# A change to a kernel

A Trainium2 kernel in Tile. Each change is traced through the code before it is run; then its result is given, and at the end why.

## The inputs

From the reference program:

~~~python
D_MODEL = 2048
BATCH = 1
SEQ = 1024
DEPTH = 1
D_MIX = D_MODEL
D_A = D_MIX // 2
CHUNK = 128
A_GROUPS = 8
A_GROUP_W = D_A // A_GROUPS
D_B = D_MIX - D_A
HEAD_DIM = 64
N_Q_HEADS = D_B // HEAD_DIM
N_KV_HEADS = 4
Q_PER_KV = N_Q_HEADS // N_KV_HEADS
D_KV = N_KV_HEADS * HEAD_DIM
WINDOW = 128
BLOCK = WINDOW
ROPE_THETA = 10000.0
NORM_EPS = 1e-5
SPLIT_SIZES = (D_A, D_A, D_A, D_B, D_KV, D_KV, D_B)
D_IN = sum(SPLIT_SIZES)
kernel_name = "hymba_gmlp_swa_sink_adaln"
_first_inputs = setup_inputs
_narrow_inputs = setup_inputs
~~~

The reference program's inputs, by name, type and shape:

~~~text
x: float32 [1, 1024, 2048]
c: float32 [1, 2048]
w_ada: float32 [1, 2048, 6144]
b_ada: float32 [1, 6144]
norm_g: float32 [1, 2048]
w_in: float32 [1, 2048, 5632]
ln_v_g: float32 [1, 1024]
ln_v_b: float32 [1, 1024]
w_spatial: float32 [1, 8, 128, 128]
b_spatial: float32 [1, 8, 128]
sinks: float32 [1, 16]
w_out: float32 [1, 2048, 2048]
w_ada_final: float32 [2048, 4096]
b_ada_final: float32 [4096]
final_norm_g: float32 [2048]
~~~

## The kernel

This version passes the check below. Parts that the changes do not touch are left out, as marked.

~~~python
from collections import deque
from contextlib import ExitStack
import numpy as np
import concourse.bass as bass
import concourse.tile as tile
from concourse import mybir
from concourse._compat import with_exitstack
F32 = mybir.dt.float32
F32R = mybir.dt.float32r
AF = mybir.ActivationFunctionType
ALU = mybir.AluOpType
P = 128
D = 2048
S = 1024
KT = D // P
EPS = 1e-5
# ... lines 17 to 32 stand in the diff
    def __init__(self):
        self.big, self.half, self.of = deque(), deque(), {}
    def add(self, bigs):
        for b in bigs:
            pair = b[:, :512], b[:, 512:]
            self.of[id(b)] = b, pair
            for x, y in (pair, pair[::-1]):
                self.of[id(x)] = b, y
            self.big.append(b)
    def drop(self, bigs):
        gone = {id(b) for b in bigs}
        assert gone <= {id(b) for b in self.big}, len(gone - {id(b) for b in self.big})
        self.big = deque(b for b in self.big if id(b) not in gone)
    def al2(self):
        if not self.big:
            raise MemoryError(f"{len(self.half)} halves left")
        return self.big.popleft()
    def al(self):
        if not self.half:
            self.half.extend(self.of[id(self.al2())][1])
        return self.half.popleft()
    def fr(self, t):
        b, other = self.of[id(t)]
        if b is t:
            self.big.append(t)
        elif any(x is other for x in self.half):
            self.half = deque(x for x in self.half if x is not other)
            self.big.append(b)
        else:
            self.half.append(t)
def two(t):
    return t.rearrange("p (a b) -> p a b", a=2)
@with_exitstack
def hybrid_layer(ctx: ExitStack, tc: tile.TileContext, A, out):
    nc = tc.nc
    sp, act, dve, pool, pe = nc.sync, nc.scalar, nc.vector, nc.gpsimd, nc.tensor
    sb = ctx.enter_context(tc.tile_pool(name="sb", bufs=1))
    psum = ctx.enter_context(tc.tile_pool(name="psum", bufs=1, space=bass.MemoryType.PSUM))
    dram = ctx.enter_context(tc.tile_pool(name="dram", bufs=1, space=bass.MemoryType.DRAM))
    def st(shape, name):
        return sb.tile(shape, F32, tag=name, name=name)
    smalls, turn = {}, {}
    def sm(w, tag, bufs=4, p=P):
        i = turn.get(tag, 0)
        turn[tag] = i + 1
        key = (tag, i % bufs)
        if key not in smalls:
            smalls[key] = st([p, w], f"{tag}_s{i}")
        return smalls[key]
    banks8 = {t: [psum.tile([P, 512], F32, tag=f"{t}{i}", name=f"{t}{i}") for i in range(4)] for t in ("mm", "att")}
    sc_bank, pt_bank, pv_bank = banks8["att"][:2], banks8["att"][2], banks8["att"][3]
    cols = st([P, NCOL], "cols")
    ident = st([P, P], "ident")
    mask = st([P, 256], "mask")
    ones = st([P, P], "ones")
# ... lines 88 to 90 left out
    mhalf = st([P, 8], "mhalf")
    scale_c, shift_c, gate_c, scf_c, shf_c = (st([P, KT], n) for n in ("scale_c", "shift_c", "gate_c", "scf_c", "shf_c"))
    corr = st([P, 16], "corr")
    corr2 = st([P, 8], "corr2")
    rx = st([P, 8], "rx")
    arenas = [Arena(), Arena(), Arena()]
    def lend(stack, kind, name, n):
        p = stack.enter_context(tc.tile_pool(name=f"p_{name}", bufs=1, reuse_waits="tile"))
        made = [p.tile([P, 1024], F32, tag=f"{name}{i}", name=f"{name}{i}") for i in range(n)]
        arenas[kind].add(made)
        return made
    def al2(kind=0):
        return arenas[kind].al2()
    def al(kind=0):
        return arenas[kind].al()
    def fr(*ts):
        for t in ts:
            next(a for a in arenas if id(t) in a.of).fr(t)
    def halves(t):
        return next(a for a in arenas if id(t) in a.of).of[id(t)][1]
    both, front, heads = ExitStack(), ExitStack(), ExitStack()
    lend(both, 2, "w", NW)
    lend(both, 1, "r", NR)
    lend(both, 0, "f", NF)
    front_r = lend(front, 1, "fr", NB - NW - NR - NF)
# ... lines 116 to 128 stand in the diff
        return r
    def split_w(src, on_pool=False):
        hi, lo = al(2), al(2)
        act.activation(R(hi), src, AF.Copy)
        (pool if on_pool else dve).tensor_tensor(R(lo), src, hi, op=ALU.subtract)
        return hi, lo
    def mod_col(kind, kt, dst):
        at = C_B + 16 * ADA[kind] + kt
        prev = cols[:, at:at + 1]
        for hf in range(2):
            t = al2()
            sp.dma_start(out=t, in_=A["ada"][ADA[kind], kt][:, hf * 1024:hf * 1024 + 1024])
            o = dst if hf else sm(1, "pc")
            dve.tensor_tensor_reduce(t, t, cb[hf], scale=1.0, scalar=prev, op0=ALU.mult, op1=ALU.add, accum_out=o)
            prev = o
            fr(t)
            yield
# ... lines 146 to 159 stand in the diff
        act.activation(t, bank[:KT, :P], AF.Copy)
        sp.dma_start(out=rows_d[i], in_=t)
    def load_row(i, pc, t):
        src = rows_d[i].rearrange("k p -> (k p)")[pc * 512:pc * 512 + 512]
        sp.dma_start(out=t, in_=src.partition_broadcast(P))
        return t
    def mm3(o, lh, ll, rh, rl, first, last, on=False):
        pe.matmul(o, lhsT=lh, rhs=rh, start=first, stop=False, skip_group_check=on)
        pe.matmul(o, lhsT=lh, rhs=rl, start=False, stop=False, skip_group_check=on)
        pe.matmul(o, lhsT=ll, rhs=rh, start=False, stop=last, skip_group_check=on)
    def grab(dst, ps):
        with tc.high_priority():
            act.activation(dst, ps, AF.Copy)
    H = {}
    def feature_major(ps, c, W, kt):
        w = slice(c * P, c * P + P)
        mm3(ps, R(W[0])[:, w], R(W[1])[:, w], R(H[kt][0]), R(H[kt][1]), kt == 0, kt == KT - 1)
    def token_major(ps, t, W, kt, w, opens=True, closes=True):
        tk = slice(t * P, t * P + P)
        mm3(ps, R(H[kt][0])[:, tk], R(H[kt][1])[:, tk], R(W[0])[:, w], R(W[1])[:, w],
            opens and kt == 0, closes and kt == KT - 1)
# ... lines 181 to 190 left out
    bg, side = deque(), []
    credit = [0.0, 0.0]
    def soon():
        return tc.high_priority(600)
    def tick():
        credit[0] += credit[1]
        while credit[0] >= 1 and side:
# ... lines 198 to 201 left out
            except StopIteration:
                side.pop(0)
    def drain():
        while side:
            credit[0] = 1
            tick()
    def background(n):
        while n > 0 and bg:
            try:
                next(bg[0])
# ... lines 212 to 224 stand in the diff
                fr(*W)
            if after_kt is not None:
                after_kt(kt)
            tick()
            if bgn and kt % 2:
                background(bgn[kt // 2 % len(bgn)])
        return banks
    def build_h(h, kt, rb):
        x, hi, lo = al(), al(1), al(1)
        sp.dma_start(out=x, in_=A["xT"][h, kt])
        dve.scalar_tensor_tensor(x, x, scale_c[:, kt:kt + 1], rb, op0=ALU.mult, op1=ALU.mult)
        act.activation(x, x, AF.Identity, bias=shift_c[:, kt:kt + 1])
        sp.dma_start(out=h_d[h, kt], in_=x)
        act.activation(R(hi), x, AF.Copy)
        dve.tensor_tensor(R(lo), x, hi, op=ALU.subtract)
        fr(x)
        H[kt] = hi, lo
    def rope(X1, X2, ta, tb, cos, sin):
        dve.tensor_tensor(ta, X1, cos, op=ALU.mult)
        pool.tensor_tensor(tb, X2, sin, op=ALU.mult)
        dve.tensor_tensor(ta, ta, tb, op=ALU.subtract)
# ... lines 246 to 249 left out
        dve.tensor_tensor(R(ta), ta, X1, op=ALU.subtract)
        act.activation(R(tb), X2, AF.Copy)
        dve.tensor_tensor(R(X2), X2, tb, op=ALU.subtract)
# ... lines 253 to 269 left out
    def v_stage(ps):
        for t in range(4):
            src = ps[t // 2][:, (t % 2) * 256:(t % 2) * 256 + 256].rearrange("p (k d) -> p k d", k=4)
# ... lines 273 to 277 left out
    def scores(h, kv, pair, n, Q):
# ... lines 279 to 282 left out
        lo = P if h == 0 and n == 0 else 0
        mk = mask[:, lo:]
        nm, d2, e2, r2 = sm(2, "nm"), sm(2, "d2"), sm(2, "e2"), sm(2, "r2")
        ps = [p[:, 256 * i + lo:256 * i + 256] for i in range(2)]
# ... lines 287 to 340 left out
    def stack(kv, pair):
        Qs[kv, pair] = q_stack(parts[kv], pair)
    done = [0]
    def attention(h):
        units = [(kv, pair, n) for kv in range(4) for pair in range(2) for n in range(4)]
        p, pt = {}, {}
        for s_ in range(len(units) + 3):
            if 0 <= s_ - 2 < len(units):
                pt[s_ - 2] = probs_t(*p.pop(s_ - 2))
            if 0 <= s_ - 3:
                values(*units[s_ - 3], *pt.pop(s_ - 3))
                done[0] = s_ - 2
            if s_ < len(units):
                kv, pair, n = units[s_]
                p[s_] = scores(h, kv, pair, n, Qs[kv, pair])
                if n == 3:
                    fr(*Qs.pop((kv, pair)))
                    if kv < 3:
                        stack(kv + 1, pair)
                if pair == 0 and n == 2 and kv < 3:
                    rope_q(kv + 1)
            yield
    waiting = []
    def z_mul(h, base, zz):
# ... lines 365 to 371 stand in the diff
            z_mul(*waiting.pop(0)[1:])
    def silu_gate(ps, h, base, need):
        zz = [al() for _ in range(4)]
        for c in range(4):
            with tc.high_priority():
                act.activation(zz[c], ps[c], AF.Silu)
        waiting.append((need, h, base, zz))
        settle()
    def prep_spatial(h):
        wsp, rg = al2(), al2()
        if h:
            sp.dma_start(out=wsp, in_=spat_d[0])
            sp.dma_start(out=rg, in_=spat_d[1])
            return wsp, rg
        w3 = wsp.rearrange("p (g t) -> p g t", g=8)
        sp.dma_start(out=w3, in_=A["wsT"])
        sp.dma_start(out=rg, in_=A["bs"].rearrange("g t -> (g t)").partition_broadcast(P))
        dve.tensor_tensor(w3, w3, tril.unsqueeze(1).broadcast_to((P, 8, P)), op=ALU.mult)
# ... lines 390 to 397 left out
        sp.dma_start(out=spat_d[0], in_=wsp)
        sp.dma_start(out=spat_d[1], in_=rg)
# ... lines 400 to 421 left out
    def spatial(h):
        wsp, rg = prep_spatial(h)
        for g in range(8):
# ... lines 425 to 429 left out
            dve.scalar_tensor_tensor(s.rearrange("p (a b) -> p a b", a=4), b.rearrange("p (a b) -> p a b", a=4),
                                     cols[:, C_LG + g:C_LG + g + 1],
                                     rg[:, g * P:g * P + P].unsqueeze(1).broadcast_to((P, 4, P)),
                                     op0=ALU.mult, op1=ALU.add)
            sp.dma_start(out=s_d[h, g], in_=s)
            fr(s)
            if g % 2:
                yield
        fr(wsp, rg)
        for t in range(4):
            fr(*VA.pop(t))
    ops, wts, stale = {}, {}, []
    sets = [banks8["mm"], banks8["att"]]
    def w_load(u, b):
        name, c = u
        wts[b] = [al2() for _ in range(2)]
        for jj in range(2):
            sp.dma_start(out=two(wts[b][jj]), in_=A["ww"][PAIRS.index(name), c, BLOCKS.index(b), jj])
    def w_sums():
        wts["t2"] = [al2() for _ in range(2)]
        for jj in range(2):
# ... lines 451 to 457 stand in the diff
            dve.tensor_tensor(R(lo), wts[w][jj], hi, op=ALU.subtract)
            ah, al_ = ops[op][jj]
# ... lines 460 to 476 stand in the diff
        made = []
# ... lines 478 to 486 stand in the diff
                    dve.tensor_tensor(total, total, t, op=ALU.subtract if b[0] == "-" else ALU.add)
                    fr(t)
            hi, lo = al2(1), al2(1)
            act.activation(R(hi), total, AF.Copy)
            dve.tensor_tensor(R(lo), total, hi, op=ALU.subtract)
# ... lines 492 to 511 stand in the diff
                    final(q, s, t[s])
        def past(q):
            t = [al() for _ in range(4)]
# ... lines 515 to 581 stand in the diff
            w_load(nxt, "22")
# ... lines 583 to 596 stand in the diff
    act.activation(cb[0], cb[0], AF.Silu)
    for q in range(2):
# ... lines 599 to 611 stand in the diff
        tk = slice((T % 4) * P, (T % 4) * P + P)
        mm3(B8[T], R(hi)[:, tk], R(lo)[:, tk], R(W[0]), R(W[1]), kt == 0, kt == KT - 1)
    for kt in range(KT):
        if kt == 2:
            sp.dma_start(out=ident, in_=A["ident"])
        a = scale_c[:, kt:kt + 1]
        for _ in mod_col("scale", kt, a):
            pass
        if kt % 2 == 0:
            wr = chunk(A["win"][GI["va0"], kt // 2])
        dve.tensor_tensor(a, a, cols[:, C_G + kt:C_G + kt + 1], op=ALU.mult)
        for h in range(2):
            x, hi, lo = al(), al(1), al(1)
            sp.dma_start(out=x, in_=A["xT"][h, kt])
# ... lines 626 to 640 stand in the diff
            va_mm(T, kt, W)
        fr(*W)
    def va_out(i):
        for T in range(8):
            v = al()
            if T % 2:
                with tc.high_priority():
                    dve.tensor_copy(v, B8[T])
            else:
                grab(v, B8[T])
# ... lines 651 to 694 stand in the diff
    dve.tensor_scalar(nsnk, snk, -1.0, None, op0=ALU.mult)
    K1.extend(al(1) for _ in range(4))
    K2.extend(al(1) for _ in range(4))
    V.extend(al(1) for _ in range(5))
    kprev.append(al2(1))
    pring.extend(al() for _ in range(3))
    tt.extend(al() for _ in range(4))
    def gate_bg():
        for kt in range(KT):
            yield from mod_col("gate", kt, gate_c[:, kt:kt + 1])
        to_row(0, gate_c, banks8["att"][3])
    def corr_bg():
        to_row(3, shift_c, banks8["att"][3])
        misc = al()
        for pc in range(4):
            load_row(3, pc, misc)
            for c2 in range(4):
                t = al2()
                sp.dma_start(out=t, in_=A["wvaT"][pc, c2])
                for i in range(2):
                    c = 2 * c2 + i
                    acc_ = corr[:, c:c + 1] if pc % 2 else corr2[:, c:c + 1]
                    prev = 0.0 if pc == 0 else (corr2 if pc % 2 else corr)[:, c:c + 1]
                    ti = t[:, 512 * i:512 * i + 512]
                    dve.tensor_tensor_reduce(ti, ti, misc, scale=1.0, scalar=prev,
                                             op0=ALU.mult, op1=ALU.add, accum_out=acc_)
                fr(t)
# ... lines 722 to 735 stand in the diff
        cs[:] = [al(), al()]
        for i, n in enumerate(("cos", "sin")):
            sp.dma_start(out=cs[i], in_=A[n][h])
        kk = [al() for _ in range(4)]
        for kv in range(4):
            YB[kv] = al(), al()
        for i in range(2):
            grab(kk[2 + i], kq["kv"][i])
        def q_grab(ps, kvs):
            for i in range(4):
                grab(YB[kvs[i // 2]][i % 2], ps[i])
        q_grab(kq["q0"], (0, 1))
        kparts = rope(kk[2], kk[3], kk[0], kk[1], *cs)
        k_stack(kparts, 0)
        rope_q(0)
        stack(0, 0)
        v_stage(kq["kv"][2:])
        stack(0, 1)
        for j in range(1, 4):
            k_stack(kparts, j)
        fr(*kk)
        side.append(attention(h))
        def start(kt):
# ... lines 759 to 767 stand in the diff
                background(1)
        ln = norm_v(h)
# ... lines 770 to 776 stand in the diff
        side.append(spatial(h))
        drain()
        fr(*cs)
    bg.append(corr_bg())
# ... lines 781 to 812 stand in the diff
        sp.dma_start(out=m, in_=s_d[h, f])
        pool.tensor_tensor(t, t, m, op=ALU.mult)
        sp.dma_start(out=us_d[h, f], in_=t)
        fr(m, t)
    def z_final(q, s, t):
        h, f = q // 2, 4 * (q % 2) + s
        m = al()
# ... lines 820 to 885 stand in the diff
    from concourse.bass_utils import run_bass_kernel_spmd
    def col(v):
        return np.asarray(v).reshape(-1, P).T
    x = np.asarray(x).reshape(S, D)
    w_ada = np.asarray(w_ada)[0]
    w_fin = np.asarray(w_ada_final)
    b_ada = np.asarray(b_ada)[0]
    b_fin = np.asarray(b_ada_final)
    w_in = np.asarray(w_in)[0]
    w_out = np.asarray(w_out)[0]
    parts = [w_ada[:, D:2 * D], w_ada[:, :D], w_ada[:, 2 * D:], w_fin[:, D:], w_fin[:, :D]]
    biases = [b_ada[D:2 * D], b_ada[:D], b_ada[2 * D:], b_fin[D:], b_fin[:D]]
    ada = np.stack([p.T.reshape(KT, P, D) for p in parts])
    cols = np.concatenate([col(np.asarray(norm_g)[0])] + [col(b) for b in biases]
                          + [col(final_norm_g), col(np.asarray(ln_v_g)[0]), col(np.asarray(ln_v_b)[0])], axis=1)
    u, va, za = w_in[:, :1024], w_in[:, 1024:2048], w_in[:, 2048:3072]
    q, k, v, zb = w_in[:, 3072:4096], w_in[:, 4096:4352], w_in[:, 4352:4608], w_in[:, 4608:]
    qp = q.reshape(D, 4, 4, 2, 32).transpose(0, 1, 3, 2, 4).reshape(D, 1024)
    kp = k.reshape(D, 4, 2, 32).transpose(0, 2, 1, 3).reshape(D, 256)
# ... lines 905 to 915 stand in the diff
    sin = np.tile(np.sin(ang).T, (4, 1)).reshape(P, 2, 512).transpose(1, 0, 2)
    qi, kj = np.arange(P)[:, None], np.arange(256)[None, :]
    rel = qi + P - kj
    ok = (rel >= 0) & (rel < P)
    mask = np.where(ok, 0.0, NEG).astype(np.float32)
    arrays = {
        "xT": x.T.reshape(KT, P, 2, 512).transpose(2, 0, 1, 3),
        "xn": x.reshape(8, P, D),
        "c": np.asarray(c).reshape(D),
        "ada": ada,
        "cols": cols,
# ... lines 927 to 932 stand in the diff
        "cos": cos, "sin": sin, "mask": mask,
        "ident": np.eye(P, dtype=np.float32),
        "tril": np.triu(np.ones((P, P), np.float32)),
    }
    arrays = {n: np.ascontiguousarray(a) for n, a in arrays.items()}
    nc = bacc.Bacc("TRN2", target_bir_lowering=False, num_devices=1, dynamic_dma_scratch_size=1024)
    A = {n: nc.dram_tensor(n, a.shape, mybir.dt.from_np(a.dtype), kind="ExternalInput").ap() for n, a in arrays.items()}
    out = nc.dram_tensor("out", (8, P, D), F32, kind="ExternalOutput").ap()
    with tile.TileContext(nc) as tc:
        hybrid_layer(tc, A, out)
    r = run_bass_kernel_spmd(nc, [arrays], core_ids=[0])
    return r.results[0]["out"].reshape(1, S, D)
~~~

## The check

Each version is built for the chip and then run in the instruction-level simulator with its race detector on. The run must end, and the outputs must be finite and agree with the reference within bounds. A version can fail by a data race, a semaphore race, a deadlock, NaN or inf, wrong values, a read of memory that it has not written, or a refusal by the build. The simulator fills memory that was never written with NaN and refuses most reads of bytes that still belong to an earlier tile. Tile gives a tile its slot at its first write; tiles of one tag take their slots in the order in which the code first writes them, while other ready work may be reordered; a deadlock over slots is found when the kernel is built.

## Change 1, to the kernel above

~~~diff
--- before.py
+++ after.py
@@ -17,16 +17,16 @@
 NEG = -1e30
 NB = 53
 NW, NR, NF = 3, 28, 18
+NO, NT, NY = 28, 4, 7
 GROUPS = ["kv", "q0", "q1", "va0", "va1", "zb0", "zb1"]
 GI = {g: i for i, g in enumerate(GROUPS)}
-PAIRS = ["u", "za", "o0", "o1"]
+PAIRS = ["u", "za"]
 BLOCKS = ["11", "21", "12", "22"]
 ADA = {"scale": 0, "shift": 1, "gate": 2, "scale_f": 3, "shift_f": 4}
 C_G, C_B, C_FG, C_LG, C_LB, NCOL = 0, 16, 96, 112, 120, 128
-ROWS = {
-    "h": [([0, 1, 2, 3], [8, 9, 10, 11]), ([4, 5, 6, 7], [12, 13, 14, 15])],
-    "y": [([8, 9, 10, 11], [12, 13, 14, 15]), ([0, 1, 2, 3], [4, 5, 6, 7])],
-}
+ROWS = [([0, 1, 2, 3], [8, 9, 10, 11]), ([4, 5, 6, 7], [12, 13, 14, 15])]
+O_KTS = list(range(8, KT)) + list(range(8))
+LAG = 4
 def R(t):
     return t.bitcast(F32R)
 class Arena:
@@ -116,13 +116,17 @@
     cb = [al2(), al2()]
     rows_d = dram.tile([5, KT, P], F32, name="rows_d")
     h_d = dram.tile([2, KT, P, 512], F32, name="h_d")
-    y_d = dram.tile([2, KT, P, 512], F32, name="y_d")
+    y_d = dram.tile([2, 8, P, 512], F32, name="y_d")
+    wlo_d = dram.tile([len(GROUPS), KT, P, 512], F32, name="wlo_d")
+    sum_d = dram.tile([2, 2, P, 1024], F32, name="sum_d")
     v_d = dram.tile([8, 2, P, 512], F32, name="v_d")
     s_d = dram.tile([2, 8, P, 512], F32, name="s_d")
     us_d = dram.tile([2, 8, P, 512], F32, name="us_d")
-    part_d = dram.tile([4, 4, 4, P, 512], F32, name="part_d")
+    part_d = dram.tile([2, 5, 4, P, 512], F32, name="part_d")
+    cb_d = dram.tile([2, P, 1024], F32, name="cb_d")
+    rx_d = dram.tile([2, 4, P], F32, name="rx_d")
     spat_d = dram.tile([2, P, 1024], F32, name="spat_d")
-    x1_d = dram.tile([8, 2, P, 512], F32, name="x1_d")
+    x1_d = dram.tile([8, 4, P, 512], F32, name="x1_d")
     def chunk(src):
         r = al2()
         sp.dma_start(out=two(r), in_=src)
@@ -146,14 +150,6 @@
     def rstd_cols(dst, ss, n):
         dve.tensor_scalar(ss, ss, 1.0 / n, EPS, op0=ALU.mult, op1=ALU.add)
         pool.tensor_tensor(dst, ss, mhalf[:, :dst.shape[1]], op=ALU.pow)
-    def spread(cols_, b, dst):
-        dg = al()
-        for t in range(4):
-            dve.tensor_scalar(dg[:, t * P:t * P + P], ident, cols_[:, t:t + 1], None, op0=ALU.mult)
-        for t in range(4):
-            pe.matmul(b[:, t * P:t * P + P], lhsT=ones, rhs=dg[:, t * P:t * P + P], start=True, stop=True)
-        act.activation(dst, b, AF.Copy)
-        fr(dg)
     def to_row(i, c, bank):
         pe.transpose(bank[:KT, :P], c, ident)
         t = sm(P, "row", bufs=1, p=KT)
@@ -212,13 +208,20 @@
                 n -= 1
             except StopIteration:
                 bg.popleft()
-    def project(gs, tags, bgn=None, after_kt=None, pool_lo=()):
+    def project(h, gs, tags, bgn=None, after_kt=None, pool_lo=()):
         banks = {g: banks8[t] for g, t in zip(gs, tags)}
         for kt in range(KT):
             for g in gs:
                 if kt % 2 == 0:
                     H[g] = chunk(A["win"][GI[g], kt // 2])
-                W = split_w(halves(H[g])[kt % 2], on_pool=g in pool_lo)
+                src = halves(H[g])[kt % 2]
+                if h:
+                    W = al(2), al(2)
+                    act.activation(R(W[0]), src, AF.Copy)
+                    sp.dma_start(out=W[1], in_=wlo_d[GI[g], kt])
+                else:
+                    W = split_w(src, on_pool=g in pool_lo)
+                    sp.dma_start(out=wlo_d[GI[g], kt], in_=W[1])
                 if kt % 2:
                     fr(H.pop(g))
                 kt_step(g, banks[g], W, kt)
@@ -365,7 +368,7 @@
         for c in range(4):
             y = YB[base + c // 2][c % 2]
             pool.tensor_tensor(y, y, zz[c], op=ALU.mult)
-            sp.dma_start(out=y_d[h, 8 + 2 * base + c], in_=y)
+            sp.dma_start(out=y_d[h, 2 * base + c], in_=y)
             fr(zz[c], y)
     def settle():
         while waiting and done[0] >= waiting[0][0]:
@@ -451,7 +454,7 @@
             t3, t2 = wts["12"][jj], wts["t2"][jj]
             pool.tensor_tensor(t3, wts["22"][jj], t3, op=ALU.subtract)
             pool.tensor_tensor(t2, t3, wts["11"][jj], op=ALU.add)
-    def product(op, w, bank, feature, refill, first):
+    def product(op, w, bank, refill, first):
         for jj in range(2):
             hi, lo = al2(2), al2(2)
             act.activation(R(hi), wts[w][jj], AF.Copy)
@@ -460,17 +463,24 @@
             for i in range(2):
                 for s in range(4):
                     n, m = slice(512 * i, 512 * i + 512), slice(512 * i + s * P, 512 * i + s * P + P)
-                    x, y = ((hi, lo), (ah, al_)) if feature else ((ah, al_), (hi, lo))
-                    mm3(bank[s], R(x[0])[:, m], R(x[1])[:, m], R(y[0])[:, n], R(y[1])[:, n],
+                    mm3(bank[s], R(hi)[:, m], R(lo)[:, m], R(ah)[:, n], R(al_)[:, n],
                         first and jj + i == 0, jj + i == 2, not first)
             fr(hi, lo)
         while stale:
-            op_make(*stale.pop())
-        if refill:
-            stale.append((op, *refill))
-    SUMS = {"11": ["11"], "s2": ["21", "22", "-11"], "12": ["12"], "s3": ["11", "-21"], "s1": ["21", "22"], "22": ["22"],
-            "s4": ["12", "11", "-21", "-22"]}
-    def op_make(name, src, kind, c):
+            refill_(*stale.pop())
+        if refill is not None:
+            stale.append((op, refill))
+    def refill_(op, c):
+        if c == 1:
+            op_make(op, 1)
+            return
+        for t in ops.pop(op):
+            fr(*t)
+        for kt in load_y.pop(0):
+            y_make(kt)
+    SUMS = {"11": ["11"], "s2": ["21", "22", "=0", "-11", "=1"], "12": ["12"], "s3": ["11", "-21"], "s1": ["+0"], "22": ["22"],
+            "s4": ["12", "-1"]}
+    def op_make(name, c):
         if name in ops:
             for t in ops.pop(name):
                 fr(*t)
@@ -478,9 +488,15 @@
         for jj in range(2):
             total = None
             for b in SUMS[name]:
+                if b[0] == "=":
+                    sp.dma_start(out=sum_d[int(b[1]), jj], in_=total)
+                    continue
                 t = al2()
-                rows_ = ROWS[kind][c][int(b[-1]) - 1]
-                sp.dma_start(out=two(t), in_=src[int(b[-2]) - 1, rows_[2 * jj]:rows_[2 * jj] + 2].rearrange("k p t -> p k t"))
+                if len(b) > 1 and b[-2] in "+-":
+                    sp.dma_start(out=t, in_=sum_d[int(b[-1]), jj])
+                else:
+                    rows_ = ROWS[c][int(b[-1]) - 1]
+                    sp.dma_start(out=two(t), in_=h_d[int(b[-2]) - 1, rows_[2 * jj]:rows_[2 * jj] + 2].rearrange("k p t -> p k t"))
                 if total is None:
                     total = t
                 else:
@@ -492,20 +508,24 @@
             fr(total)
             made.append((hi, lo))
         ops[name] = made
-    def unit(u, k, nxt, refill=None, final=None, hook=None):
+    def unit(u, k, nxt, refill=None, final=None):
         name, c = u
-        feature = name in ("u", "za")
         g = PAIRS.index(name)
         X, Y = sets[k % 2], sets[1 - k % 2]
         def evac(fn):
             with tc.high_priority():
                 for s in range(4):
                     fn(s)
-        def add(o, bank, t):
-            evac(lambda s: dve.tensor_tensor(o[s], bank[s], t[s], op=ALU.add))
+        def copy(bank):
+            t = [al() for _ in range(4)]
+            evac(lambda s: act.activation(t[s], bank[s], AF.Copy))
+            return t
+        def add(t, bank):
+            evac(lambda s: dve.tensor_tensor(t[s], bank[s], t[s], op=ALU.add))
+            return t
         def leave(q, t):
             for s in range(4):
-                if final is None:
+                if c == 0:
                     sp.dma_start(out=part_d[g, q, s], in_=t[s])
                     fr(t[s])
                 else:
@@ -515,67 +535,54 @@
             for s in range(4):
                 sp.dma_start(out=t[s], in_=part_d[g, q, s])
             return t
-        def hk(i):
-            if hook is not None:
-                hook(i)
+        def plus(t, p):
+            for s in range(4):
+                dve.tensor_tensor(t[s], t[s], p[s], op=ALU.add)
+            return t
         w_load(u, "21")
-        product("11", "11", X, feature, refill, True)
-        p1 = [al() for _ in range(4)]
-        evac(lambda s: act.activation(p1[s], X[s], AF.Copy))
+        p1 = past(4) if c else None
+        product("11", "11", X, refill, True)
+        if c:
+            add(p1, X)
+        else:
+            leave(4, copy(X))
         for jj in range(2):
             pool.tensor_tensor(wts["11"][jj], wts["22"][jj], wts["t2"][jj], op=ALU.subtract)
         if c:
-            u2, u3, c21 = past(1), past(3), past(2)
-            for t in (u2, u3, c21):
-                for s in range(4):
-                    pool.tensor_tensor(t[s], t[s], p1[s], op=ALU.add)
+            c12 = plus(past(1), p1)
+            c22 = plus(past(3), p1)
+        product("s2", "t2", Y, refill, True)
+        if c:
+            add(c12, Y)
+            c21 = plus(past(2), p1)
             fr(*p1)
             c11 = past(0)
-        hk(0)
-        product("s2", "t2", Y, feature, refill, True)
-        if c == 0:
-            u2 = [al() for _ in range(4)]
-            add(u2, Y, p1)
         else:
-            add(u2, Y, u2)
-        hk(1)
-        product("12", "21", X, feature, refill, False)
-        if c == 0:
-            c11 = [al() for _ in range(4)]
-            evac(lambda s: act.activation(c11[s], X[s], AF.Copy))
-        else:
-            add(c11, X, c11)
-        leave(0, c11)
+            c12 = copy(Y)
+        product("12", "21", X, refill, False)
+        leave(0, add(c11, X) if c else copy(X))
         for jj in range(2):
             pool.tensor_tensor(wts["21"][jj], wts["21"][jj], wts["t2"][jj], op=ALU.subtract)
         fr(*wts.pop("t2"))
-        hk(2)
-        product("s3", "12", Y, feature, refill, False)
-        if c == 0:
-            u3 = [al() for _ in range(4)]
-            add(u3, Y, p1)
+        product("s3", "12", Y, refill, False)
+        if c:
+            add(c22, Y)
         else:
-            add(u3, Y, u3)
+            c22 = copy(Y)
         fr(*wts.pop("12"))
         w11 = wts.pop("11")
         if nxt:
             w_load(nxt, "11")
         n11 = wts.pop("11", None)
         wts["11"] = w11
-        hk(3)
-        product("s1", "11", X, feature, refill, True)
-        add(u3, X, u3)
-        leave(3, u3)
+        product("s1", "11", X, refill, True)
+        leave(3, add(c22, X))
         fr(*wts.pop("11"))
         if nxt:
             wts["11"] = n11
             w_load(nxt, "12")
-        hk(4)
-        product("22", "21", Y, feature, refill, False)
-        if c == 0:
-            c21 = p1
-        add(c21, Y, c21)
-        leave(2, c21)
+        product("22", "21", Y, refill, False)
+        leave(2, add(c21, Y) if c else copy(Y))
         fr(*wts.pop("21"))
         w22 = wts.pop("22")
         if nxt:
@@ -583,14 +590,11 @@
             w_sums()
         n22 = wts.pop("22", None)
         wts["22"] = w22
-        hk(5)
-        product("s4", "22", X, feature, refill, False)
-        add(u2, X, u2)
-        leave(1, u2)
+        product("s4", "22", X, refill, False)
+        leave(1, add(c12, X))
         fr(*wts.pop("22"))
         if nxt:
             wts["22"] = n22
-        hk(6)
     pool.memset(ones, 1.0)
     sp.dma_start(out=cb[1][:1, :], in_=A["c"][1024:].unsqueeze(0))
     act.dma_start(out=cb[0], in_=A["c"][:1024].partition_broadcast(P))
@@ -599,13 +603,14 @@
         w = slice(512 * q, 512 * q + 512)
         pe.matmul(banks8["att"][2 + q], lhsT=ones[:1, :], rhs=cb[1][:1, w], start=True, stop=True)
         act.activation(cb[1][:, w], banks8["att"][2 + q], AF.Silu)
+    for i in range(2):
+        sp.dma_start(out=cb_d[i], in_=cb[i])
     dve.memset(mhalf, -0.5)
     sp.dma_start(out=cols, in_=A["cols"])
     dve.tensor_scalar(cols[:, C_B:C_B + 16], cols[:, C_B:C_B + 16], 1.0, None, op0=ALU.add)
     dve.tensor_scalar(cols[:, C_B + 48:C_B + 64], cols[:, C_B + 48:C_B + 64], 1.0, None, op0=ALU.add)
     B8 = banks8["mm"] + banks8["att"]
     XA = {}
-    acc = [al(), al()]
     rb = [al(), al()]
     def va_mm(T, kt, W):
         hi, lo = XA[T // 4, kt]
@@ -626,15 +631,8 @@
             act.activation(R(hi), x, AF.Copy, scale=a)
             dve.scalar_tensor_tensor(R(lo), x, a, hi, op0=ALU.mult, op1=ALU.subtract)
             XA[h, kt] = hi, lo
-            if kt == 0:
-                act.activation(acc[h], x, AF.Square)
-            else:
-                q = al()
-                act.activation(q, x, AF.Square)
-                pool.tensor_tensor(acc[h], acc[h], q, op=ALU.add)
-                fr(q)
             fr(x)
-        W = split_w(halves(wr)[kt % 2], on_pool=True)
+        W = split_w(halves(wr)[kt % 2])
         if kt % 2:
             fr(wr)
         for T in range(8):
@@ -651,44 +649,42 @@
             sp.dma_start(out=v_d[T, i], in_=v)
             fr(v)
     va_out(0)
-    with tc.high_priority():
-        b = B8[0]
+    v8 = st([P, 16], "v8")
+    def squares(T):
+        for i in range(2):
+            t = al2()
+            sp.dma_start(out=t, in_=A["xn"][T][:, 1024 * i:1024 * i + 1024])
+            act.activation(t, t, AF.Square, accum_out=v8[:, 8 * i + T:8 * i + T + 1])
+            fr(t)
+    va1 = {}
+    for kt in range(KT):
+        for _ in mod_col("shift", kt, shift_c[:, kt:kt + 1]):
+            pass
+        if kt % 2 == 0:
+            wr = chunk(A["win"][GI["va1"], kt // 2])
+        W = split_w(halves(wr)[kt % 2])
+        if kt % 2:
+            fr(wr)
         for T in range(8):
-            pe.matmul(b[:, T:T + 1], lhsT=acc[T // 4][:, (T % 4) * P:(T % 4) * P + P], rhs=ones[:, :1], start=True, stop=True)
-        v8 = sm(8, "v8", bufs=1)
-        dve.tensor_scalar(v8, b[:, :8], 1.0 / D, EPS, op0=ALU.mult, op1=ALU.add)
-        pool.tensor_tensor(rx, v8, mhalf, op=ALU.pow)
-    fr(*acc)
-    va1 = {}
-    order = [(kt, T) for kt in range(2) for T in range(2, 8)] + ["spread"] + [(kt, T) for kt in range(2) for T in range(2)]
-    order += [(kt, T) for kt in range(2, KT) for T in range(8)]
-    left = {kt: 8 for kt in range(KT)}
-    for step in order:
-        if step == "spread":
+            va_mm(T, kt, W)
+        fr(*W, *XA.pop((0, kt)), *XA.pop((1, kt)))
+        if kt < 4:
+            squares(2 * kt)
+            squares(2 * kt + 1)
+        if kt == 4:
+            dve.tensor_tensor(v8[:, :8], v8[:, :8], v8[:, 8:], op=ALU.add)
+            dve.tensor_scalar(v8[:, :8], v8[:, :8], 1.0 / D, EPS, op0=ALU.mult, op1=ALU.add)
+            pool.tensor_tensor(rx, v8[:, :8], mhalf, op=ALU.pow)
             for h in range(2):
-                spread(rx[:, 4 * h:4 * h + 4], B8[h], rb[h])
-            continue
-        kt, T = step
-        if kt not in va1:
-            for _ in mod_col("shift", kt, shift_c[:, kt:kt + 1]):
-                pass
-            if kt % 2 == 0:
-                wr = chunk(A["win"][GI["va1"], kt // 2])
-            va1[kt] = split_w(halves(wr)[kt % 2], on_pool=True)
-            if kt % 2:
-                fr(wr)
-        va_mm(T, kt, va1[kt])
-        left[kt] -= 1
-        if not left[kt]:
-            fr(*va1[kt], *XA.pop((0, kt)), *XA.pop((1, kt)))
-            if kt > 0:
-                for k in ([0, 1] if kt == 1 else [kt]):
-                    build_h(0, k, rb[0])
+                sp.dma_start(out=rx_d[h].rearrange("t p -> p t"), in_=rx[:, 4 * h:4 * h + 4])
+                sp.dma_start(out=rb[h], in_=rx_d[h].rearrange("t p -> (t p)").partition_broadcast(P))
+        while kt >= 6 and len(H) <= min(kt, 2 * (kt - 6) + 1):
+            build_h(0, len(H), rb[0])
     va_out(1)
     arenas[1].drop(front_r)
     front.close()
     lend(heads, 0, "hf", NB - NW - NR - NF)
-    kq = project(["kv", "q0"], ["att", "mm"], pool_lo=("q0",))
+    kq = project(0, ["kv", "q0"], ["att", "mm"], pool_lo=("q0",))
     sp.dma_start(out=tril, in_=A["tril"])
     sp.dma_start(out=mask, in_=A["mask"])
     sp.dma_start(out=snk, in_=A["sinks"].partition_broadcast(P))
@@ -722,14 +718,11 @@
                 yield
         fr(misc)
         to_row(4, corr, banks8["att"][3])
-    def final_bg():
+    def scf_bg():
         for kt in range(KT):
             yield from mod_col("scale_f", kt, scf_c[:, kt:kt + 1])
         dve.tensor_tensor(scf_c, scf_c, cols[:, C_FG:C_FG + 16], op=ALU.mult)
         to_row(1, scf_c, banks8["att"][3])
-        for kt in range(KT):
-            yield from mod_col("shift_f", kt, shf_c[:, kt:kt + 1])
-        to_row(2, shf_c, banks8["att"][3])
     dve.memset(corr, 0.0)
     def half(h, kq):
         done[0], credit[0], credit[1] = 0, 0.0, 0.0
@@ -759,9 +752,9 @@
             if kt == 4:
                 credit[0], credit[1] = 0.0, 0.88
         bgn = (1,)
-        q1 = project(["q1"], ["mm"], bgn=bgn, after_kt=start, pool_lo=("q1",))["q1"]
+        q1 = project(h, ["q1"], ["mm"], bgn=bgn, after_kt=start, pool_lo=("q1",))["q1"]
         q_grab(q1, (2, 3))
-        ps = project(["zb0"], ["mm"], bgn=bgn, pool_lo=("zb0",))["zb0"]
+        ps = project(h, ["zb0"], ["mm"], bgn=bgn, pool_lo=("zb0",))["zb0"]
         silu_gate(ps, h, 0, 16)
         if h == 0:
             while len(bg) > 1:
@@ -770,7 +763,9 @@
         def last(kt):
             fr(*H.pop(kt))
             next(ln, None)
-        ps = project(["zb1"], ["mm"], bgn=bgn, after_kt=last, pool_lo=("zb1",))["zb1"]
+            if h == 0:
+                build_h(1, kt, rb[1])
+        ps = project(h, ["zb1"], ["mm"], bgn=bgn, after_kt=last, pool_lo=("zb1",))["zb1"]
         for _ in ln:
             pass
         silu_gate(ps, h, 2, 32)
@@ -781,32 +776,36 @@
     bg.append(gate_bg())
     half(0, kq)
     background(1000)
-    for kt in range(KT):
-        build_h(1, kt, rb[1])
     fr(*rb)
     for j in range(4):
         act.activation(R(kprev[0][:, P * j:P * j + P]), K1[j][:, 384:], AF.Copy)
         act.activation(R(kprev[0][:, 512 + P * j:512 + P * j + P]), K2[j][:, 384:], AF.Copy)
     V[0], V[4] = V[4], V[0]
-    bg.append(final_bg())
-    kq = project(["q0"], ["mm"], bgn=(1,), pool_lo=("q0",))
-    kq.update(project(["kv"], ["att"], bgn=(1,)))
+    bg.append(scf_bg())
+    kq = project(1, ["q0"], ["mm"], bgn=(1,))
+    kq.update(project(1, ["kv"], ["att"], bgn=(1,)))
     half(1, kq)
     background(1000)
     fr(*cb, *K1, *K2, *V, *kprev, *pring, *tt)
     heads.close()
     both.close()
     arenas[:] = [Arena(), Arena(), Arena()]
-    last_ = ctx.enter_context(ExitStack())
-    lend(last_, 2, "t", 4)
-    lend(last_, 1, "o", 28)
-    lend(last_, 0, "g", NB - 32)
-    UNITS = [("u", 0), ("za", 0), ("u", 1), ("za", 1), ("o0", 0), ("o1", 0), ("o0", 1), ("o1", 1)]
-    for b in ("11", "12", "22"):
-        w_load(UNITS[0], b)
-    w_sums()
-    for n in SUMS:
-        op_make(n, h_d, "h", 0)
+    keep, last_ = ctx.enter_context(ExitStack()), ctx.enter_context(ExitStack())
+    lend(keep, 1, "o", NO)
+    lend(last_, 2, "t", NT)
+    lend(last_, 0, "g", NB - NO - NT)
+    yy, load_y = {}, [[8], [9], [10, 11], [], [12, 13], [14, 15], []]
+    def y_split(kt, h, t):
+        hi, lo = al(1), al(1)
+        act.activation(R(hi), t, AF.Copy)
+        dve.tensor_tensor(R(lo), t, hi, op=ALU.subtract)
+        fr(t)
+        yy[kt, h] = hi, lo
+    def y_make(kt):
+        for h in range(2):
+            t = al()
+            sp.dma_start(out=t, in_=y_d[h, kt - 8])
+            y_split(kt, h, t)
     def u_final(q, s, t):
         h, f = q // 2, 4 * (q % 2) + s
         m = al()
@@ -820,66 +819,124 @@
         sp.dma_start(out=m, in_=us_d[h, f])
         act.activation(t, t, AF.Silu)
         pool.tensor_tensor(t, t, m, op=ALU.mult)
-        sp.dma_start(out=y_d[h, f], in_=t)
-        fr(m, t)
+        fr(m)
+        if q in (1, 2):
+            sp.dma_start(out=us_d[h, f], in_=t)
+            fr(t)
+            late.append((f, h))
+        else:
+            y_split(f, h, t)
+    late = []
+    UNITS = [("u", 0), ("za", 0), ("u", 1), ("za", 1)]
+    w_load(UNITS[0], "11")
+    op_make("11", 0)
+    for b in ("12", "22"):
+        w_load(UNITS[0], b)
+    w_sums()
+    for n in list(SUMS)[1:]:
+        op_make(n, 0)
+    for k, u in enumerate(UNITS):
+        unit(u, k, UNITS[k + 1] if k < 3 else None, {1: 1, 3: 2}.get(k), {2: u_final, 3: z_final}.get(k))
+    refill_(*stale.pop())
+    last_.close()
+    for a in (0, 2):
+        arenas[a] = Arena()
+    flow = ctx.enter_context(ExitStack())
+    lend(flow, 1, "y", 32 - NO)
+    lend(flow, 2, "v", NY)
+    lend(flow, 0, "x", NB - 32 - NY)
+    for f, h in late:
+        t = al()
+        sp.dma_start(out=t, in_=us_d[h, f])
+        y_split(f, h, t)
     ssq = st([P, 32], "ssq")
     rows, kept = {}, {}
-    def o_final(g):
-        def final(q, s, t):
-            T, c = 4 * (q // 2) + s, 2 * g + q % 2
-            x = al()
-            sp.dma_start(out=x, in_=A["xn"][T][:, 512 * c:512 * c + 512])
-            dve.tensor_tensor(t, t, rows["g", q % 2], op=ALU.mult)
-            pool.tensor_tensor(t, t, x, op=ALU.add)
-            act.activation(x, t, AF.Square, accum_out=ssq[:, 4 * T + c:4 * T + c + 1])
-            dve.tensor_tensor(t, t, rows["a", q % 2], op=ALU.mult)
-            fr(x)
-            if g == 0:
-                sp.dma_start(out=x1_d[T, q % 2], in_=t)
-                fr(t)
-            else:
-                kept[T, c] = t
-                if q in (1, 2):
-                    finish(T)
-        return final
+    cb[:] = [al2(), al2()]
+    for i in range(2):
+        sp.dma_start(out=cb[i], in_=cb_d[i])
+    def shf_bg():
+        for kt in range(KT):
+            yield from mod_col("shift_f", kt, shf_c[:, kt:kt + 1])
+        fr(*cb)
+    def o_final(T, g):
+        t, x = al(), al()
+        sp.dma_start(out=x, in_=A["xn"][T][:, 512 * g:512 * g + 512])
+        with tc.high_priority():
+            dve.tensor_tensor(t, B8[T], rows["g", g], op=ALU.mult)
+        (dve if g == 3 else pool).tensor_tensor(t, t, x, op=ALU.add)
+        act.activation(x, t, AF.Square, accum_out=ssq[:, 4 * T + g:4 * T + g + 1])
+        dve.tensor_tensor(t, t, rows["a", g], op=ALU.mult)
+        fr(x)
+        if g < 2:
+            sp.dma_start(out=x1_d[T, g], in_=t)
+            fr(t)
+        else:
+            kept[T, g] = t
     def finish(T):
         v, r = sm(1, "fv"), sm(1, "frs")
         dve.reduce_sum(v, ssq[:, 4 * T:4 * T + 4], axis=mybir.AxisListType.X)
         rstd_cols(r, v, D)
-        for c in range(4):
-            if c < 2:
+        for g in (0, 1, 2, 3):
+            if g < 2:
                 t = al()
-                sp.dma_start(out=t, in_=x1_d[T, c])
+                sp.dma_start(out=t, in_=x1_d[T, g])
             else:
-                t = kept.pop((T, c))
-            if c == 3:
+                t = kept.pop((T, g))
+            if g == 2:
                 act.activation(t, t, AF.Copy, scale=r)
-                pool.tensor_tensor(t, t, rows["b", c], op=ALU.add)
+                pool.tensor_tensor(t, t, rows["b", g], op=ALU.add)
             else:
-                dve.scalar_tensor_tensor(t, t, r, rows["b", c], op0=ALU.mult, op1=ALU.add)
-            sp.dma_start(out=out[T][:, 512 * c:512 * c + 512], in_=t)
+                dve.scalar_tensor_tensor(t, t, r, rows["b", g], op0=ALU.mult, op1=ALU.add)
+            sp.dma_start(out=out[T][:, 512 * g:512 * g + 512], in_=t)
             fr(t)
-    def o_hook(g):
-        def hook(i):
-            if i == 0:
-                for q in range(2):
-                    for n, row in (("g", 0), ("a", 1)):
-                        rows[n, q] = load_row(row, 2 * g + q, al())
-            if i == 4 and g:
+    wo, wr = {}, None
+    bg.append(shf_bg())
+    steps = [(g, i) for g in range(4) for i in range(KT)]
+    def o_mm(T, g, i):
+        tk = slice((T % 4) * P, (T % 4) * P + P)
+        hi, lo = yy[O_KTS[i], T // 4]
+        mm3(B8[T], R(hi)[:, tk], R(lo)[:, tk], R(wo[g, i][0]), R(wo[g, i][1]), i == 0, i == KT - 1)
+    def o_done(h, g):
+        for T in range(4 * h, 4 * h + 4):
+            o_final(T, g)
+            if g == 3:
+                finish(T)
+        if h and g < 3:
+            fr(rows.pop(("g", g)), rows.pop(("a", g)))
+    for k in range(len(steps)):
+        g, i = steps[k]
+        if i == 0:
+            rows["g", g] = load_row(0, g, al())
+            rows["a", g] = load_row(1, g, al())
+        if i % 2 == 0:
+            wr = chunk(A["wo"][g, O_KTS[i] // 2])
+        wo[g, i] = split_w(halves(wr)[i % 2])
+        if i % 2:
+            fr(wr)
+        for T in range(4):
+            o_mm(T, g, i)
+        if i == KT - 1:
+            if g == 3:
                 for c in range(4):
                     rows["b", c] = load_row(2, c, al())
-            if i == 6:
-                for q in range(2):
-                    for n in "ga":
-                        fr(rows.pop((n, q)))
-        return hook
-    for k, u in enumerate(UNITS):
-        name, c = u
-        nxt = UNITS[k + 1] if k + 1 < len(UNITS) else None
-        refill = {1: (h_d, "h", 1), 3: (y_d, "y", 0), 5: (y_d, "y", 1)}.get(k)
-        final = {("u", 1): u_final, ("za", 1): z_final, ("o0", 1): o_final(0), ("o1", 1): o_final(1)}.get(u)
-        hook = o_hook(int(name[1])) if u in (("o0", 1), ("o1", 1)) else None
-        unit(u, k, nxt, refill, final, hook)
+            o_done(0, g)
+            if g == 2:
+                background(1000)
+                to_row(2, shf_c, banks8["mm"][0])
+        if k >= LAG and k < len(steps) - 1:
+            p = steps[k - LAG]
+            for T in range(4, 8):
+                o_mm(T, *p)
+            fr(*wo.pop(p))
+            if p[1] == KT - 1:
+                o_done(1, p[0])
+        background(1)
+    rest = steps[len(steps) - 1 - LAG:]
+    for T in range(4, 8):
+        for p in rest:
+            o_mm(T, *p)
+        o_final(T, 3)
+        finish(T)
 def kernel(x, c, w_ada, b_ada, norm_g, w_in, ln_v_g, ln_v_b, w_spatial, b_spatial,
            sinks, w_out, w_ada_final, b_ada_final, final_norm_g):
     import concourse.bacc as bacc
@@ -905,11 +962,12 @@
     blocks = {"kv": np.concatenate([kp, v], 1), "q0": qp[:, :512], "q1": qp[:, 512:],
               "va0": va[:, :512], "va1": va[:, 512:], "zb0": zb[:, :512], "zb1": zb[:, 512:]}
     win = np.stack([blocks[g].reshape(8, 2, P, 512).transpose(0, 2, 1, 3) for g in GROUPS])
-    def paired(w, kind):
+    def paired(w):
         t = w.reshape(KT, P, 2, 512)
-        return np.stack([np.stack([t[ROWS[kind][c][int(b[0]) - 1], :, int(b[1]) - 1].reshape(2, 2, P, 512).transpose(0, 2, 1, 3)
+        return np.stack([np.stack([t[ROWS[c][int(b[0]) - 1], :, int(b[1]) - 1].reshape(2, 2, P, 512).transpose(0, 2, 1, 3)
                                    for b in BLOCKS]) for c in range(2)])
-    ww = np.stack([paired(u, "h"), paired(za, "h"), paired(w_out[:, :1024], "y"), paired(w_out[:, 1024:], "y")])
+    ww = np.stack([paired(u), paired(za)])
+    wo = w_out.reshape(8, 2, P, 4, 512).transpose(3, 0, 2, 1, 4)
     inv = (np.float32(10000.0) ** (-np.arange(0, 64, 2, dtype=np.float32) / np.float32(64))).astype(np.float32)
     ang = (np.arange(S, dtype=np.float32)[:, None] * inv[None, :]).astype(np.float32)
     cos = np.tile(np.cos(ang).T, (4, 1)).reshape(P, 2, 512).transpose(1, 0, 2)
@@ -927,6 +985,7 @@
         "wvaT": va.T.reshape(4, 2, P, 4, 512).transpose(3, 0, 2, 1, 4).reshape(4, 4, P, 1024),
         "win": win,
         "ww": ww,
+        "wo": wo,
         "wsT": np.asarray(w_spatial)[0].transpose(2, 0, 1),
         "bs": np.asarray(b_spatial)[0],
         "sinks": np.asarray(sinks)[0],
~~~

### Trace

1. Hunks in order.
 - Constants: NO=28, NT=4, NY=7, LAG=4; `PAIRS` keeps u and za.
 - DRAM: new wlo_d, sum_d, cb_d, rx_d; y_d shrinks to 8 rows; part_d is [2,5,4,...]; x1_d gets 4 columns.
 - `spread` goes. `project` takes h and, for h=1, loads the low part from wlo_d. y_d index loses its 8.
 - `product` loses `feature`, `op_make` loses src and kind, `refill_` is new; sums spill to sum_d.
 - `unit` is reordered, with part 4 holding the first product.
 - Front: cb saved, acc gone, squares from xn, rx through rx_d, `build_h(0,...)` spread over the shift loop.
 - `half`: `build_h(1,...)` moves into `last`; shift_f moves to the end.
 - Tail: y operands live in arena 1; a plain output projection with w_out uses all eight banks. The host adds "wo".

2. `project`: are all wlo_d entries written before being read? h=0 runs kv, q0, q1, zb0, zb1, each with `sp.dma_start(out=wlo_d[GI[g], kt], in_=W[1])`. h=1 reads the same five groups and kt 0..15. Shapes are [P,512] on both sides. Arena 2 holds 3 bigs, or 6 halves, and each step takes 2 and frees them. The DRAM write precedes the read in traced order, so Tile orders them.

3. Is `W[1]` legal as an operand? It is DMA-written as F32, then read as `R(W[1])`. All other printed writers of arenas 1 and 2 use an R view. The bytes are those of a low part already written through R, so the values are right. The Trainium skill says a float32r DMA destination always casts, and casts need GpSimd, so the F32 form is a legal DMA. Whether the builder demands an R-typed producer for a matmul operand is not printed, and the Trainium skill does not say. The arenas kept apart by use hint at some such check. This stays an open risk.

4. `unit` algebra. Bank X: "11" opens, "12" adds, "s1" opens, "s4" adds. Bank Y: "s2" opens, then "s3" and "22" add.
 - c=0 leaves part4=P1, part0=P1+P2, part3=s2+s3+s1, part2=s2+s3+p22, part1=s2+s1+s4.
 - c=1: p1=part4+X. c12=part1+p1, +Y(s2), +X(s1+s4). c22=part3+p1, +Y(s2+s3), +X(s1). c21=part2+p1, +Y. c11=part0+X, where X holds its own P1+P2.
 Each output gets both halves once. part_d index 4 is inside size 5, g is 0 or 1, and all five parts are written in units 0 and 1.

5. `SUMS`. s2: total=21+22 stored as sum 0, minus 11 stored as sum 1. s1 loads sum 0. s4=12−sum1=12+11−21−22, equal to the old list. "-11" has b[-2]="1", so it takes the h_d branch; "-1" and "+0" take sum_d. Refills run in order 11, s2, 12, s3, s1, 22, s4, so sum_d is renewed before s1 and s4 use it. In-place subtraction after the store is a tracked write-after-read.

6. Arena 1 in unit 3: does it run out? 28 bigs start in use by seven operands.
 - s2: pop 11 gives +4, y 8 takes 2: 2 free. "12": +4, y 9: 4 free. leave(0) makes 4 y splits, 4 bigs: 0.
 - s3: +4, y 10 and 11: 0. s1: +4, nothing loaded: 4; leave(3) takes 4: 0.
 - "22": +4, y 12,13: 0. s4: +4, y 14,15: 0. Final `refill_(*stale.pop())`: +4.
 - Late: 8 entries need 16 halves, 8 bigs: 4 left plus `lend(flow, 1, "y", 32 - NO)`=4. Exact fit.
 Each product frees an operand only after its matmuls are traced, since the stale entry waits one product.

7. Arena 0 there has 21. c=1 peak: weights 10 with block 21, then c12, c22, c21 and c11 add 8, plus one for m or a y load: about 19. It fits.

8. Front. XA takes big 2kt+h, so kt 14 and 15 sit on fr0..fr3. Does `drop` find them free? In the shift loop frees append r0, r1, ...; builds begin at kt=6 (0,1), kt=7 (2,3), up to 11 by kt=11, then one each to 15 at kt=15. They take r0..r15 from the front. fr0..fr3 come back at kt 14 and 15 at the tail as whole bigs, so the assertion holds. `len(H) <= kt` keeps shift_c[k] written before its use. `squares` covers T 0..7 by kt=3 and rx and rb are made at kt=4, before kt=6.

9. rx_d: out view "t p -> p t" and in view "(t p)" agree, giving token order. The writing side has a strided last dim; the skill says one descriptor per element, 512 of them, which is slow but legal. The sum of squares over xn equals the old sum. v8 is all written before the add.

10. `last` in half 0: H[kt] is freed, then rebuilt for h=1. Later trips read only larger kt, so none sees the new token half. rb[1] is freed after `half(0, kq)`. Arena 1 keeps 16 bigs for H instead of emptying, beside K1, K2, V and kprev at about 8, leaving about 4 for the rest, such as the Q stacks. The bodies of `norm_v` and the stack are left out; v_d's two halves per token suggest 4 bigs for VA, whose arena is unseen. Not decidable here.

11. Output projection. Step k does T 0..3 at k and T 4..7 at k−4. Live splits are 5×2=10 halves, of 14. At k=62 p=steps[58]; at k=63 none; rest=steps[59:], five entries. Each T sees i=0..15 once, in its own bank, start at i=0 and stop at i=15. `o_final` reads B8[T] before the next g opens it, in traced order.
 O_KTS[i]//2 with halves i%2 matches the parity of kt. "wo" transposes to [4,8,P,2,512], fitting `chunk`.
 y rows 8..15 come from y_d[h,kt−8], written as 2*base+c=0..7. For z, q=0 and 3 split directly; q=1 and 2 go via us_d after their m read, and `late` lists all eight.

12. Tail rows. shf_bg needs 32 trips; 48 have run by the end of g=2, and `background(1000)` closes it, freeing cb. `to_row(2, shf_c, banks8["mm"][0])` follows `o_final(0,2)` and precedes g=3. Row 1 and row 0 are written in the halves. rows b load before `finish`. x1_d columns 0 and 1 are written and read; kept holds 2 and 3. Arena 0 has 14: kept 4, b 2, rows 1 or 2, wr 1 and temporaries stay below.

13. Weighing. Values, order, stack nesting of keep/last_/flow and the countable arenas close. The riskiest new access is the F32 DMA into W[1] read as R, with bytes closed by the matching wlo_d write but operand typing unproved; next is arena 1 room in half 0. Either would be met at build. The forecast is a pass, with a refusal by the build as the main alternative.

Verdict before the run: it passes the check (chance of passing: 69 in 100).

### Result

The version passed the check. It also gave the right result on a Trainium2 chip.

## Why change 1 passed

A near version read memory that it had not written, or went out of bounds:

~~~text
RuntimeError: Attempt to read data for sbuf tensor shift_c_80 (id: 15) accessed memory that's uninitialized
~~~

From that version to this one:

~~~diff
--- before.py
+++ after.py
@@ -679,7 +679,6 @@
                 sp.dma_start(out=rx_d[h].rearrange("t p -> p t"), in_=rx[:, 4 * h:4 * h + 4])
                 sp.dma_start(out=rb[h], in_=rx_d[h].rearrange("t p -> (t p)").partition_broadcast(P))
-        if kt >= 6:
-            for k in {6: [0], 7: [1]}.get(kt, [2 * (kt - 8) + 2, 2 * (kt - 8) + 3] if kt < 15 else []):
-                build_h(0, k, rb[0])
+        while kt >= 6 and len(H) <= min(kt, 2 * (kt - 6) + 1):
+            build_h(0, len(H), rb[0])
     va_out(1)
     arenas[1].drop(front_r)
@@ -919,9 +918,10 @@
         if i == KT - 1:
             if g == 3:
-                background(1000)
-                to_row(2, shf_c, banks8["mm"][0])
                 for c in range(4):
                     rows["b", c] = load_row(2, c, al())
             o_done(0, g)
+            if g == 2:
+                background(1000)
+                to_row(2, shf_c, banks8["mm"][0])
         if k >= LAG and k < len(steps) - 1:
             p = steps[k - LAG]
~~~

The easiest place to break is the shift loop. `build_h(0, k, rb[0])` reads `shift_c[:, kt:kt + 1]` as its bias, and `mod_col("shift", kt, ...)` writes one column per trip. In trip kt only columns 0..kt exist.

The near version built two k per trip from kt=8, namely `2 * (kt - 8) + 2` and the next. At kt=13 that gives 12 and 13. At kt=14 it gives 14 and 15, and column 15 is only written in trip 15. The message names `shift_c` as uninitialized, which matches this read.

The passing line is `while kt >= 6 and len(H) <= min(kt, 2 * (kt - 6) + 1)`. It builds 0,1 at kt=6, 2,3 at kt=7 and reaches 10,11 at kt=11. After that the `kt` term caps it to one per trip, with 15 at kt=15. Write before read is the rule, from the code and the message.

The other differing lines concern `to_row(2, shf_c, banks8["mm"][0])`. In the near version it ran at g=3 before `o_done(0, g)`, so the transpose would overwrite the corner `[:KT, :P]` of `B8[0]` before `o_final` read its finished sum. The message does not show this (not run). Now it follows `o_done(0, 2)`, before g=3 reopens the bank with `i == 0`.

The trace in hindsight. Step 8 decided it: it ran the build schedule and closed the read with "`len(H) <= kt` keeps shift_c[k] written before its use". Step 12 closed the bank reuse by `to_row`.

Step 12 is false in "48 have run by the end of g=2". `background(1)` stands last in the loop body, so 47 trips have run when `to_row` is traced at k=47. That still exceeds the 32 yields plus the closing trip. Step 12 is also false in "`background(1000)` closes it, freeing cb": the 33rd `background(1)`, at k=32, already ends `shf_bg` and frees `cb`, so `background(1000)` at k=47 finds `bg` empty.

Step 3 left open whether the builder accepts an F32 DMA into `W[1]` read as R. The pass settles that the build takes it, and the chip result was right. Step 10 rested on left-out lines for arena 1 room in half 0; the build shows it fits.

To carry over. When per-column work is moved into the loop that produces the columns and runs faster than one per trip, compare the highest index consumed with the highest produced in the last few trips. When a transpose borrows an accumulation bank, check that its last reader is traced before it and the next opening matmul after it.
